# A change to a kernel

A Trainium2 kernel in Tile. Each change is traced through the code before it is run; then its result is given, and at the end why.

## The inputs

From the reference program:

~~~python
D_MODEL = 1024
BATCH = 1
SEQ = 2048
DEPTH = 2
N_MIXERS = 2
N_LAYERS_A = (DEPTH + 1) // 2
N_LAYERS_B = DEPTH // 2
MIX_WIDTH = D_MODEL
CONV_WIDTH = 3
CONV_GROUPS = 8
POOL_WINDOWS = (2, 4, 8, 16)
N_POOL_GROUPS = len(POOL_WINDOWS)
POOL_GROUP_DIM = MIX_WIDTH // N_POOL_GROUPS
PLE_DIM = 256
EPS = 1e-6
kernel_name = "hybrid_shortconv_pool_ple_trunk"
_drawn_inputs = setup_inputs
def setup_inputs(seed: int = 0) -> dict:
    key = jax.random.key(seed)
    ks = jax.random.split(key, 16)
    f32 = jnp.float32
    E, D, G = MIX_WIDTH, D_MODEL, POOL_GROUP_DIM
    nrm = lambda k, shape, fan_in: jax.random.normal(k, shape, f32) * (fan_in ** -0.5)
    gain = lambda k, shape: 1.0 + 0.02 * jax.random.normal(k, shape, f32)
    return {
        "x": jax.random.normal(ks[0], (BATCH, SEQ, D), f32),
        "p": jax.random.normal(ks[1], (DEPTH, BATCH, SEQ, PLE_DIM), f32),
        "norm_mix": gain(ks[2], (DEPTH, D)),
        "a_w_in": nrm(ks[3], (N_LAYERS_A, D, 4 * E), D),
        "a_w_conv": nrm(ks[4], (N_LAYERS_A, CONV_WIDTH, E), CONV_WIDTH),
        "a_w_out": nrm(ks[5], (N_LAYERS_A, E, D), E),
        "b_w_in": nrm(ks[6], (N_LAYERS_B, D, 2 * E), D),
        "b_w_grp": nrm(ks[7], (N_LAYERS_B, N_POOL_GROUPS, G, G), G),
        "b_scale": gain(ks[8], (N_LAYERS_B, E)),
        "b_w_out": nrm(ks[9], (N_LAYERS_B, E, D), E),
        "ple_norm": gain(ks[10], (DEPTH, D)),
        "ple_w_gate": nrm(ks[11], (DEPTH, D, D), D),
        "ple_w_proj": nrm(ks[12], (DEPTH, PLE_DIM, D), PLE_DIM),
        "final_norm": gain(ks[13], (D,)),
    }
def setup_inputs(seed=0):
    import zlib
    import numpy as np
    out = dict(_drawn_inputs(seed))
    spreads = {}
    factors = {'b_scale': 25.352, 'ple_norm': 29.417, 'final_norm': 7.523}
    for name, (base, spread) in spreads.items():
        noise = np.random.default_rng([zlib.crc32(name.encode()), seed]).standard_normal(out[name].shape)
        drawn = base * np.exp(spread * noise) if base else spread * noise
        out[name] = __import__('jax').numpy.asarray(drawn.astype(out[name].dtype))
    for name, factor in factors.items():
        out[name] = (out[name] * factor).astype(out[name].dtype)
    return out
~~~

## The kernel

This version passes the check below. Lines that stand in the diff are not repeated here, as marked.

~~~python
from contextlib import ExitStack
import concourse.bass as bass
import concourse.tile as tile
from concourse import mybir
from concourse._compat import with_exitstack
from concourse.bass_utils import run_bass_kernel_spmd as _run
from concourse.masks import make_identity
F32 = mybir.dt.float32
BF16 = mybir.dt.bfloat16
F32R = mybir.dt.float32r
AF = mybir.ActivationFunctionType
ALU = mybir.AluOpType
P = 128
D = 1024
S = 2048
T = 512
KT = D // P
NCH = S // T
PLE = 256
EPS = 1e-6
WINDOWS = (2, 4, 8, 16)
HALO = 15
G_MIX, G_PLE, G_FIN, C_CONV, C_SCALE, C_INV = 0, 16, 32, 40, 64, 72
NPAR = C_INV + HALO
W_AIN = 0
W_AOUT = 32
W_GATE = (40, 50)
W_BZ = 60
W_BOUT = 68
W_UT = 76
# ... lines 31 to 50 stand in the diff
    def wtile():
        return wk.tile([P, 528], F32, tag="wk", name="wk")
    par_sb = const.tile([P, NPAR], F32, name="par_sb")
    nc.sync.dma_start(out=par_sb, in_=par)
    def pcol(c):
        return par_sb[:, c:c + 1]
    ident2 = const.tile([P, 2, P], F32, name="ident2")
    for b in range(2):
        make_identity(nc, ident2[:, b, :])
    fold8 = const.tile([P, 8, 64], F32, name="fold8")
    for b in range(8):
        nc.gpsimd.tensor_tensor(out=fold8[:, b, :], in0=ident2[:, 0, 0:64], in1=ident2[:, 1, 64:128], op=ALU.add)
    ones_f = const.tile([P, 1], F32, name="ones_f")
    nc.vector.memset(ones_f, 1.0)
    ones_s = const.tile([P, P], F32, name="ones_s")
    nc.vector.memset(ones_s, 1.0)
    ones_r = const.tile([P, P], F32R, name="ones_r")
    nc.vector.tensor_copy(out=ones_r, in_=ones_s)
    nhalf = const.tile([P, 8], F32, name="nhalf")
    nc.vector.memset(nhalf, -0.5)
    uh = const.tile([P, KT, 2], F32, name="uh")
    nc.vector.memset(uh, 0.0)
# ... lines 73 to 84 stand in the diff
            eng.tensor_tensor(out=lo[:, c], in0=raw[:, c], in1=hi[:, c].bitcast(F32), op=ALU.subtract)
        return hi, lo
# ... lines 87 to 122 stand in the diff
        order += [("w", W_BOUT + i) for i in range(8)]
        order += gate_order(1, ch)
    loaded = []
    pos = [0]
# ... lines 127 to 136 stand in the diff
        w = loaded[pos[0]]
        pos[0] += 1
        return w
    def mm(ps, w, col, act, first, last):
        wh, wl = w[0][:, col:col + P], w[1][:, col:col + P]
        ah, al = act
        nc.tensor.matmul(out=ps, lhsT=wh, rhs=ah, start=first, stop=False)
        nc.tensor.matmul(out=ps, lhsT=wh, rhs=al, start=False, stop=False)
        nc.tensor.matmul(out=ps, lhsT=wl, rhs=ah, start=False, stop=last)
    hooks = []
    def nop(*_):
        pass
    def psum():
        return pm.tile([P, T], F32, tag="mm", name="mm")
    def dense_w(w, a, c0=0, c1=T, ps=None):
        ps = psum() if ps is None else ps
        for k in range(KT):
            mm(ps, w, k * P, (a[k][:, 0, c0:c1], a[k][:, 1, c0:c1]), k == 0, k == KT - 1)
        if hooks:
            hooks.pop(0)()
        return ps
    def dense(key, a):
        return dense_w(next_granule(key), a)
    def new_act():
        return acts.tile([P, 2, T], F32R, tag="act", name="act")
    def split_act(y):
        a = new_act()
        nc.scalar.copy(out=a[:, 0, :], in_=y)
        nc.vector.tensor_tensor(out=a[:, 1, :], in0=y, in1=a[:, 0, :].bitcast(F32), op=ALU.subtract)
        return a
    def split_scaled(h, gcol):
        a = new_act()
        nc.scalar.activation(out=a[:, 0, :], in_=h, func=AF.Copy, scale=pcol(gcol))
        nc.vector.scalar_tensor_tensor(out=a[:, 1, :], in0=h, scalar=pcol(gcol), in1=a[:, 0, :].bitcast(F32),
                                       op0=ALU.mult, op1=ALU.subtract)
        return a
    class Stat:
        def __init__(self, n=T):
            self.cols = n
            self.nb = n // P
            self.acc = st.tile([P, T], F32, tag="acc", name="acc")
            self.n = 0
            self.rb = None
        def add(self, h, eng=None, sq_eng=None):
            acc = self.acc[:, :self.cols]
            if self.n == 0:
                nc.scalar.activation(out=acc, in_=h, func=AF.Square)
            else:
                sq = wtile()[:, :self.cols]
                if sq_eng is None:
                    nc.scalar.activation(out=sq, in_=h, func=AF.Square)
                else:
                    sq_eng.tensor_tensor(out=sq, in0=h, in1=h, op=ALU.mult)
                (eng or nc.gpsimd).tensor_tensor(out=acc, in0=acc, in1=sq, op=ALU.add)
            self.n += 1
        def fin1(self):
            hi = st.tile([P, T], F32R, tag="dg", name="acc_hi")
            nc.scalar.copy(out=hi, in_=self.acc)
            lo = st.tile([P, T], F32R, tag="dg", name="acc_lo")
            nc.vector.tensor_tensor(out=lo, in0=self.acc, in1=hi.bitcast(F32), op=ALU.subtract)
            tot = pst.tile([P, 8, 64], F32, tag="st", name="tot")
            for i, part in enumerate((hi, lo)):
                nc.tensor.matmul(out=tot.rearrange("p a b -> p (a b)"), lhsT=ones_r, rhs=part,
                                 start=i == 0, stop=i == 1)
            own = wtile()[:, :T].rearrange("p (a b) -> p a b", b=64)
            nc.vector.tensor_tensor(out=own, in0=tot, in1=fold8, op=ALU.mult)
            ms = st.tile([P, 8], F32, tag="ms8", name="ms8")
            nc.vector.tensor_reduce(out=ms, in_=own, axis=mybir.AxisListType.X, op=ALU.add)
            nc.vector.tensor_scalar(out=ms, in0=ms, scalar1=1.0 / D, scalar2=EPS, op0=ALU.mult, op1=ALU.add)
            r = st.tile([P, 8], F32, tag="r8", name="r8")
            nc.gpsimd.tensor_tensor(out=r, in0=ms, in1=nhalf, op=ALU.pow)
            rs = st.tile([P, 8], F32R, tag="rs", name="rs")
            nc.vector.tensor_copy(out=rs, in_=r)
            nc.vector.tensor_tensor(out=rs[64:, :], in0=r[64:, :], in1=rs[64:, :].bitcast(F32), op=ALU.subtract)
            self.dg = st.tile([P, 8, 64], F32R, tag="dg", name="dg")
            nc.vector.tensor_tensor(out=self.dg, in0=fold8, in1=rs.bitcast(F32).unsqueeze(2).to_broadcast([P, 8, 64]),
                                    op=ALU.mult)
        def fin2(self):
            bc = pst.tile([P, T], F32, tag="st", name="bc")
            nc.tensor.matmul(out=bc, lhsT=ones_r, rhs=self.dg.rearrange("p a b -> p (a b)"), start=True, stop=True)
            self.rb = st.tile([P, T], F32, tag="rb", name="rb")
            nc.scalar.copy(out=self.rb, in_=bc)
        def fin_fast(self):
            nb = self.nb
            tot = pst.tile([P, T], F32, tag="st", name="tot")
            for b in range(nb):
                nc.tensor.matmul(out=tot[:, b:b + 1], lhsT=self.acc[:, b * P:(b + 1) * P], rhs=ones_f,
                                 start=True, stop=True)
            ms = st.tile([P, 4], F32, tag="ms", name="ms")
            nc.vector.tensor_scalar(out=ms[:, :nb], in0=tot[:, 0:nb], scalar1=1.0 / D, scalar2=EPS,
                                    op0=ALU.mult, op1=ALU.add)
            r = st.tile([P, 4], F32, tag="r", name="r")
            nc.gpsimd.tensor_tensor(out=r[:, :nb], in0=ms[:, :nb], in1=nhalf[:, :nb], op=ALU.pow)
            dg = st.tile([P, 4, P], F32, tag="dg", name="dg")
            nc.vector.tensor_tensor(out=dg[:, :nb, :], in0=ident2[:, :nb, :],
                                    in1=r[:, :nb].unsqueeze(2).to_broadcast([P, nb, P]), op=ALU.mult)
            bc = pst.tile([P, T], F32, tag="st", name="bc")
            nc.tensor.matmul(out=bc[:, :self.cols], lhsT=ones_s, rhs=dg[:, :nb, :].rearrange("p a b -> p (a b)"),
                             start=True, stop=True)
            return bc[:, :self.cols]
    def load_x(ch):
        hs = []
        for k in range(KT):
            h = hp.tile([P, T], F32, tag="h", name="h")
            nc.sync.dma_start(out=h, in_=xT[ch, :, k, :])
            hs.append(h)
        return hs
    def norm_tile(h, k, rb, eng):
# ... lines 245 to 257 stand in the diff
                for c in range(2):
# ... lines 259 to 317 stand in the diff
        held = []
        for j in range(KT):
            held.append((j, dense(("comb", j), a), dense(("w", W_BZ + j), a)))
            if s.rb is None:
                continue
            for args in held:
                ys.append(mixer_b_tile(ch, s.rb, *args))
                extra(args[0])
            held = []
        return ys
    def mixer_b_tile(ch, rb, j, q_ps, z_ps):
        w = WINDOWS[j // 2]
        q = wtile()
        nc.gpsimd.tensor_copy(out=q[:, 0:HALO], in_=qh[:, j, :])
        nc.vector.tensor_tensor(out=q[:, HALO:HALO + T], in0=q_ps, in1=rb, op=ALU.mult)
        if ch + 1 < NCH:
            nc.gpsimd.tensor_copy(out=qh[:, j, :], in_=q[:, T:T + HALO])
        end = HALO + T
        cur, step = q, 1
        while step < w:
            lo = HALO - (w - 2 * step)
            nxt = wtile()
            nc.vector.tensor_tensor(out=nxt[:, lo:end], in0=cur[:, lo:end], in1=cur[:, lo - step:end - step],
                                    op=ALU.add)
            cur, step = nxt, 2 * step
        d = wtile()
        lo = 0
        if ch == 0:
            lo = w - 1
            nc.vector.tensor_tensor(out=d[:, 0:lo], in0=cur[:, HALO:HALO + lo], in1=par_sb[:, C_INV:C_INV + lo],
                                    op=ALU.mult)
            nc.vector.tensor_tensor(out=d[:, 0:lo], in0=d[:, 0:lo], in1=q[:, HALO:HALO + lo], op=ALU.subtract)
        nc.vector.scalar_tensor_tensor(out=d[:, lo:T], in0=cur[:, HALO + lo:end], scalar=1.0 / w,
                                       in1=q[:, HALO + lo:end], op0=ALU.mult, op1=ALU.subtract)
        z = wtile()
        nc.vector.tensor_tensor(out=z[:, :T], in0=z_ps, in1=rb, op=ALU.mult)
        sg = wtile()
        nc.scalar.activation(out=sg[:, :T], in_=z[:, :T], func=AF.Sigmoid)
        nc.vector.tensor_tensor(out=z[:, :T], in0=z[:, :T], in1=sg[:, :T], op=ALU.mult)
# ... lines 357 to 370 stand in the diff
        if 2 * n <= T:
            both = pm.tile([P, 2, n], F32, tag="mm", name="mm")
            g_ps, p_ps = both[:, 0, :], both[:, 1, :]
        else:
            g_ps, p_ps = psum(), psum()
        dense_w(w, a, c0, c1, g_ps)
        for i in range(2):
            mm(p_ps, wp, ((k % 4) * 2 + i) * P, (pt[0][:, i * T + c0:i * T + c1], pt[1][:, i * T + c0:i * T + c1]),
               i == 0, i == 1)
        return g_ps, p_ps
    def gate_out(g_ps, p_ps, h, rb, c0, c1):
        t = wtile()[:, :c1 - c0]
        nc.vector.tensor_tensor(out=t, in0=g_ps, in1=rb[:, c0:c1], op=ALU.mult)
        nc.scalar.activation(out=t, in_=t, func=AF.Sigmoid)
        nc.vector.tensor_tensor(out=t, in0=p_ps, in1=t, op=ALU.mult)
        nc.vector.tensor_tensor(out=h[:, c0:c1], in0=h[:, c0:c1], in1=t, op=ALU.add)
    def gate(layer, ch, a, hs, s_in, next_gain, extra):
        hooks.extend([s_in.fin1, s_in.fin2])
        s = Stat()
        nxt = []
        pt = next_granule(("p", layer * NCH + ch))
        base = W_GATE[layer]
# ... lines 393 to 399 stand in the diff
            for kk, g_ps, p_ps in held:
                gate_out(g_ps, p_ps, hs[kk], s_in.rb, 0, T)
                if next_gain is not None:
                    nxt.append(split_scaled(hs[kk], next_gain + kk))
                s.add(hs[kk])
                extra(kk)
            held = []
        return nxt, s
    def scale_out(ch, hs, rb, k, c0, c1):
        nc.vector.scalar_tensor_tensor(out=hs[k][:, c0:c1], in0=hs[k][:, c0:c1], scalar=pcol(G_FIN + k), in1=rb,
                                       op0=ALU.mult, op1=ALU.mult)
        nc.sync.dma_start(out=out[ch, :, k, c0:c1], in_=hs[k][:, c0:c1])
    def finals(ch, hs, s):
        def last():
            s.fin2()
            for k in range(KT):
                scale_out(ch, hs, s.rb, k, 0, T)
        return [s.fin1, nop, last]
    def gate_last(layer, ch, a, hs, s_in):
        hooks.extend([s_in.fin1, s_in.fin2])
        pt = next_granule(("p", layer * NCH + ch))
        base = W_GATE[layer]
        half = T // 2
        ss = [Stat(half), Stat(half)]
        held, ws, wps = [], {}, {}
        seq = []
        for i in range(KT + LAG):
            if i < KT:
                seq.append((i, 0))
            if i >= LAG:
                seq.append((i - LAG, 1))
        def finish(hf):
            c0, c1 = hf * half, (hf + 1) * half
            on_pool = (1, 3)
            for k in on_pool:
                nc.scalar.activation(out=hs[k][:, c0:c1], in_=hs[k][:, c0:c1], func=AF.Copy, scale=pcol(G_FIN + k))
            bc = ss[hf].fin_fast()
            rb = st.tile([P, T], F32, tag="rb", name="rb")
            nc.scalar.copy(out=rb[:, :half], in_=bc)
            for q in range(2):
                o = acts.tile([P, 4, half], F32, tag="act", name="o")
                for i in range(4):
                    k = 4 * q + i
                    if k in on_pool:
                        nc.gpsimd.tensor_tensor(out=o[:, i, :], in0=hs[k][:, c0:c1], in1=rb[:, :half], op=ALU.mult)
                    else:
                        nc.vector.scalar_tensor_tensor(out=o[:, i, :], in0=hs[k][:, c0:c1], scalar=pcol(G_FIN + k),
                                                       in1=bc, op0=ALU.mult, op1=ALU.mult)
                if q == 0:
                    nc.sync.dma_start(out=out[ch, :, 0:4, c0:c1], in_=o)
                else:
                    for i in range(0, 4, 2):
                        nc.sync.dma_start(out=out[ch, :, 4 + i:6 + i, c0:c1], in_=o[:, i:i + 2, :])
# ... lines 453 to 459 stand in the diff
            if s_in.rb is None:
                continue
            for kk, h2, g_ps, p_ps in held:
                b0, b1 = h2 * half, (h2 + 1) * half
                gate_out(g_ps, p_ps, hs[kk], s_in.rb, b0, b1)
                ss[h2].add(hs[kk][:, b0:b1], nc.vector)
                if kk == KT - 1:
                    finish(h2)
            held = []
    warm = pst.tile([P, T], F32, tag="st", name="warm")
    wsrc = wk.tile([P, T], BF16, tag="wk", name="wsrc")
# ... lines 471 to 515 stand in the diff
    import concourse.bacc as bacc
    (x, p, norm_mix, a_w_in, a_w_conv, a_w_out, b_w_in, b_w_grp, b_scale, b_w_out,
     ple_norm, ple_w_gate, ple_w_proj, final_norm) = (
        np.asarray(t) for t in (x, p, norm_mix, a_w_in, a_w_conv, a_w_out, b_w_in, b_w_grp, b_scale, b_w_out,
                                ple_norm, ple_w_gate, ple_w_proj, final_norm))
    def chunks(t, nk):
        return t.reshape(NCH, T, nk, P).transpose(0, 3, 2, 1)
    def granules(w):
        n = w.shape[1] // P
# ... lines 525 to 531 stand in the diff
        parts += [granules(ple_w_gate[i]), proj]
    parts += [granules(b_w_in[0][:, D:]), granules(b_w_out[0])]
    parts += [b_w_in[0][:, :D].T.reshape(KT, P, D),
              b_w_grp[0].reshape(2, 2, 2, P, 256).transpose(0, 3, 1, 2, 4).reshape(2, P, D)]
    wts = np.concatenate(parts, axis=0)
    def cols(v):
        return v.reshape(-1, P).T
    inv = np.broadcast_to((1.0 / np.arange(1, HALO + 1)).astype(np.float32), (P, HALO))
    par = np.concatenate([cols(norm_mix), cols(ple_norm), cols(final_norm), cols(a_w_conv[0]), cols(b_scale[0]), inv],
                         axis=1)
    nc = bacc.Bacc("TRN2", target_bir_lowering=False, num_devices=1, dynamic_dma_scratch_size=1024)
    arrays, aps = {}, []
    for name, arr in (("xT", xT), ("pT", pT), ("wts", wts), ("par", par)):
        arr = np.ascontiguousarray(arr)
        arrays[f"in_{name}_dram"] = arr
        aps.append(nc.dram_tensor(f"in_{name}_dram", arr.shape, F32, kind="ExternalInput").ap())
    aps.append(nc.dram_tensor("out_0_dram", (NCH, P, KT, T), F32, kind="ExternalOutput").ap())
    with tile.TileContext(nc, schedule_with_timeline_sim=True) as tc:
        trunk_kernel(tc, *aps)
    r = _run(nc, [arrays], core_ids=[0])
    o = r.results[0]["out_0_dram"]
    return np.ascontiguousarray(o.transpose(0, 3, 2, 1)).reshape(1, S, D)
~~~

## The check

Each version is built for the chip and then run in the instruction-level simulator with its race detector on. The run must end, and the outputs must be finite and agree with the reference within bounds. A version can fail by a data race, a semaphore race, a deadlock, NaN or inf, wrong values, a read of memory that it has not written, or a refusal by the build. The simulator fills memory that was never written with NaN and refuses most reads of bytes that still belong to an earlier tile. Tile gives a tile its slot at its first write; tiles of one tag take their slots in the order in which the code first writes them, while other ready work may be reordered; a deadlock over slots is found when the kernel is built. The race detector takes semaphore waits and drains, with what follows from them, as order. Queue order serves between TensorE's matmuls and transposes, except in the row-tile case below; on another engine it does not order a compute instruction's write after an earlier compute instruction's read, whatever the distance. It also counts as data races, when nothing orders them, two engines on one PSUM bank and 32-partition quadrant, reads included; two matmuls from different row tiles of one tiling mode into one bank and quadrant; and two Pool instructions in which different Q7 cores both read or both write the same 16 partitions, the cores being counted from each operand's start partition. A wait on an engine's compute instruction covers its earlier compute instructions. Most reads of SBUF or PSUM bytes last written under another tensor's name are refused, padding included.

## Change 1, to the kernel above

~~~diff
--- before.py
+++ after.py
@@ -31,20 +31,19 @@
 W_GRP = 84
 LOOK = 3
 NWARM = 10
-FOLD_AT = {7: 2, 15: 3}
+FOLD_AT = {1: 2, 5: 3}
+HK = D // 2
 LAG = 3
 @with_exitstack
 def trunk_kernel(ctx: ExitStack, tc: tile.TileContext, xT, pT, wts, par, out):
     nc = tc.nc
     const = ctx.enter_context(tc.tile_pool(name="const", bufs=1))
-    wring = ctx.enter_context(tc.tile_pool(name="wring", bufs=5))
-    wproj = ctx.enter_context(tc.tile_pool(name="wproj", bufs=1))
-    rawp = ctx.enter_context(tc.tile_pool(name="rawp", bufs=3))
-    acts = ctx.enter_context(tc.tile_pool(name="acts", bufs=16))
-    hp = ctx.enter_context(tc.tile_pool(name="hp", bufs=16))
-    wk = ctx.enter_context(tc.tile_pool(name="wk", bufs=12))
+    wring = ctx.enter_context(tc.tile_pool(name="wring", bufs=4))
+    rawp = ctx.enter_context(tc.tile_pool(name="rawp", bufs=4))
+    acts = ctx.enter_context(tc.tile_pool(name="acts", bufs=28))
+    hp = ctx.enter_context(tc.tile_pool(name="hp", bufs=10))
+    wk = ctx.enter_context(tc.tile_pool(name="wk", bufs=10))
     st = ctx.enter_context(tc.tile_pool(name="st", bufs=2))
-    wcp = ctx.enter_context(tc.tile_pool(name="wcp", bufs=2))
     pm = ctx.enter_context(tc.tile_pool(name="pm", bufs=7, space=bass.MemoryType.PSUM))
     pst = ctx.enter_context(tc.tile_pool(name="pst", bufs=1, space=bass.MemoryType.PSUM))
     dram = ctx.enter_context(tc.tile_pool(name="dram", bufs=1, space=bass.MemoryType.DRAM))
@@ -73,12 +72,13 @@
     qh = const.tile([P, KT, HALO], F32, name="qh")
     nc.vector.memset(qh, 0.0)
     wcomb = [dram.tile([P, KT, P], F32, name=f"wcomb{j}", tag=f"wcomb{j}") for j in range(KT)]
+    y_dram = [dram.tile([P, T], F32, name=f"ydr{j}", tag=f"ydr{j}") for j in range(2 * KT)]
     def load_raw(raw, src, parts=1):
         n = D // parts
         for i in range(parts):
             nc.sync.dma_start(out=raw[:, i * n:(i + 1) * n], in_=src[:, i * n:(i + 1) * n])
-    def split_raw(raw, hi, lo, parts=1, eng=nc.vector):
-        n = D // parts
+    def split_raw(raw, hi, lo, parts=1, eng=nc.vector, n=D):
+        n = n // parts
         for i in range(parts):
             c = slice(i * n, (i + 1) * n)
             nc.scalar.copy(out=hi[:, c], in_=raw[:, c])
@@ -87,36 +87,60 @@
     def wpair(pool, tag):
         w = pool.tile([P, 2, D], F32R, tag=tag, name="w")
         return w[:, 0, :], w[:, 1, :]
-    PLACE = {"proj": (wproj, "wproj"), "proj2": (wproj, "wproj"), "p": (wproj, "pt"), "pt": (wproj, "pt")}
+    sums = {}
+    def load_sums(pair, part):
+        if part == 0:
+            raw1 = rawp.tile([P, D], F32, tag="raw", name="raw")
+            load_raw(raw1, wts[W_AIN + 2 * pair])
+            raw2 = rawp.tile([P, D], F32, tag="raw", name="raw")
+            load_raw(raw2, wts[W_AIN + 2 * pair + 1])
+            sums[pair] = raw1, raw2
+            return split_raw(raw1, *wpair(wring, "w"))
+        raw1, raw2 = sums[pair][:2]
+        if part == 1:
+            s12 = rawp.tile([P, D], F32, tag="raw", name="s12")
+            nc.vector.tensor_tensor(out=s12[:, :HK], in0=raw2[:, :HK], in1=raw2[:, HK:], op=ALU.add)
+            nc.vector.tensor_tensor(out=s12[:, HK:], in0=s12[:, :HK], in1=raw1[:, :HK], op=ALU.subtract)
+            sums[pair] = raw1, raw2, s12
+            return split_raw(s12, *wpair(wring, "w"))
+        if part == 2:
+            s34 = rawp.tile([P, D], F32, tag="raw", name="s34")
+            nc.vector.tensor_tensor(out=s34[:, :HK], in0=raw1[:, :HK], in1=raw2[:, :HK], op=ALU.subtract)
+            nc.vector.tensor_tensor(out=s34[:, HK:], in0=raw1[:, HK:], in1=sums[pair][2][:, HK:], op=ALU.subtract)
+            return split_raw(s34, *wpair(wring, "w"))
+        hi, lo = wpair(wring, "w")
+        split_raw(raw2[:, HK:], hi[:, :HK], lo[:, :HK], n=HK)
+        return hi, lo
     def load_granule(key):
+        kind, idx = key
+        if kind == "sum":
+            return load_sums(*idx)
         raw = rawp.tile([P, D], F32, tag="raw", name="raw")
-        kind, idx = key
         if kind == "comb":
             load_raw(raw, wcomb[idx].rearrange("p k e -> p (k e)"))
         else:
             load_raw(raw, pT[idx] if kind == "p" else wts[idx])
-        if kind == "proj3":
+        if kind in ("p", "pt"):
             hi, lo = (new_act().rearrange("p a t -> p (a t)") for _ in range(2))
         else:
-            hi, lo = wpair(*PLACE.get(kind, (wring, "w")))
+            hi, lo = wpair(wring, "w")
         return split_raw(raw, hi, lo)
     order = []
-    def proj_kind(h, layer, ch):
-        return "proj" if h == 0 else "proj3" if (layer, ch) == (1, NCH - 1) else "proj2"
     def gate_order(layer, ch):
         base = W_GATE[layer]
         r = [("p", layer * NCH + ch)]
         for h in range(2):
-            r += [(proj_kind(h, layer, ch), base + 8 + h)] + [("w", base + 4 * h + o) for o in range(4)]
+            r += [("pt", base + 8 + h)] + [("w", base + 4 * h + o) for o in range(4)]
         return r
     for ch in range(NCH):
-        for i in range(32):
-            order.append(("w", W_AIN + i))
+        if ch % 2 == 0:
+            order += [("sum", (i, part)) for i in range(16) for part in range(4)]
+        for i in range(8):
+            order.append(("w", W_AOUT + i))
             if ch == 0 and i in FOLD_AT:
                 g = FOLD_AT[i]
                 order += [("pt", W_GRP + 1)] if g == 2 else []
                 order += [("w", W_UT + 2 * g), ("w", W_UT + 2 * g + 1)]
-        order += [("w", W_AOUT + i) for i in range(8)]
         order += gate_order(0, ch)
         for j in range(KT):
             order += [("comb", j), ("w", W_BZ + j)]
@@ -127,10 +151,7 @@
     look = [LOOK]
     def prefetch(upto):
         while len(loaded) < len(order) and len(loaded) <= upto:
-            nk = order[len(loaded)]
-            if nk[0] == "proj2" and len(loaded) > pos[0]:
-                break
-            loaded.append(load_granule(nk))
+            loaded.append(load_granule(order[len(loaded)]))
     def next_granule(key):
         prefetch(pos[0] + look[0])
         assert order[pos[0]] == key, (order[pos[0]], key)
@@ -245,13 +266,9 @@
         hn = wtile()[:, :T]
         eng.tensor_tensor(out=hn, in0=h, in1=rb, op=ALU.mult)
         return split_scaled(hn, G_MIX + k)
-    def fold(g, wg, u, pool, tag):
+    def fold(g, wg, u):
         for half in range(2):
-            if pool is hp:
-                sb = [pool.tile([P, 4, P], F32, tag=tag, name="wc") for _ in range(2)]
-            else:
-                both = pool.tile([P, 2, 4, P], F32, tag=tag, name="wc")
-                sb = [both[:, i, :, :] for i in range(2)]
+            both = rawp.tile([P, 2, 4, P], F32, tag="raw", name="wc")
             for kk in range(4):
                 k = half * 4 + kk
                 ps = pm.tile([P, 2, P], F32, tag="mm", name="mm")
@@ -259,59 +276,109 @@
                     col = ((g % 2) * 2 + c) * PLE
                     mm(ps.rearrange("p a b -> p (a b)"), u[c], k * P,
                        (wg[0][:, col:col + PLE], wg[1][:, col:col + PLE]), c == 0, c == 1)
-                if pool is hp:
-                    nc.scalar.copy(out=sb[0][:, kk, :], in_=ps[:, 0, :])
-                    nc.vector.tensor_copy(out=sb[1][:, kk, :], in_=ps[:, 1, :])
+                nc.scalar.copy(out=both[:, :, kk, :], in_=ps)
+            for i in range(2):
+                nc.sync.dma_start(out=wcomb[2 * g + i][:, half * 4:half * 4 + 4, :], in_=both[:, i, :, :])
+    def product(ps, w, col, x, first):
+        for kk in range(4):
+            mm(ps, w, col + kk * P, (x[kk][:, 0, :], x[kk][:, 1, :]), first and kk == 0, kk == 3)
+    def copied(ps):
+        c = wtile()[:, :T]
+        nc.scalar.copy(out=c, in_=ps)
+        return c
+    def added(ps, c):
+        o = wtile()[:, :T]
+        nc.vector.tensor_tensor(out=o, in0=ps, in1=c, op=ALU.add)
+        return o
+    def pair_of(i, X):
+        pa, pb = psum(), psum()
+        w = next_granule(("sum", (i, 0)))
+        product(pa, w, 0, X["x11"], True)
+        product(pb, w, HK, X["x21"], True)
+        c1 = copied(pa)
+        m1 = added(pb, c1)
+        w = next_granule(("sum", (i, 1)))
+        product(pa, w, HK, X["t2"], False)
+        c2 = copied(pa)
+        pc = psum()
+        product(pc, w, 0, X["t1"], True)
+        c5 = copied(pc)
+        w = next_granule(("sum", (i, 2)))
+        product(pa, w, 0, X["t3"], False)
+        n2 = added(pa, c5)
+        product(pc, w, HK, X["x22"], False)
+        m2 = added(pc, c2)
+        w = next_granule(("sum", (i, 3)))
+        product(pa, w, 0, X["t4"], False)
+        if hooks:
+            hooks.pop(0)()
+        return m1, m2, pa, n2
+    def mixer_a(sc, X):
+        ys = []
+        for j in range(KT):
+            cs1, cs2, v1, v2 = pair_of(2 * j, X)
+            us = []
+            for t, (c, v) in enumerate(((cs1, v1), (cs2, v2))):
+                u = wtile()
+                nc.gpsimd.tensor_copy(out=u[:, 0:2], in_=uh[:, j, :] if t == 0 else us[0][:, T:T + 2])
+                nc.vector.tensor_tensor(out=u[:, 2:2 + T], in0=v, in1=c, op=ALU.mult)
+                us.append(u)
+            if sc == 0:
+                nc.gpsimd.tensor_copy(out=uh[:, j, :], in_=us[1][:, T:T + 2])
+            cvs = []
+            for u in us:
+                cv = wtile()
+                nc.scalar.activation(out=cv[:, :T], in_=u[:, 0:T], func=AF.Copy, scale=pcol(C_CONV + j))
+                for t in (1, 2):
+                    nc.vector.scalar_tensor_tensor(out=cv[:, :T], in0=u[:, t:t + T],
+                                                   scalar=pcol(C_CONV + 8 * t + j),
+                                                   in1=cv[:, :T], op0=ALU.mult, op1=ALU.add)
+                cvs.append(cv)
+            z1, z2, b1, b2 = pair_of(2 * j + 1, X)
+            for t, (z, b) in enumerate(((z1, b1), (z2, b2))):
+                cv = cvs[t][:, :T]
+                zs = wtile()[:, :T]
+                nc.scalar.activation(out=zs, in_=z, func=AF.Sigmoid)
+                nc.vector.tensor_tensor(out=zs, in0=z, in1=zs, op=ALU.mult)
+                nc.vector.tensor_tensor(out=cv, in0=cv, in1=zs, op=ALU.mult)
+                if t == 0:
+                    y = hp.tile([P, T], F32, tag="h", name="y")
+                    nc.vector.tensor_tensor(out=y, in0=b, in1=cv, op=ALU.mult)
+                    ys.append(y)
                 else:
-                    nc.scalar.copy(out=both[:, :, kk, :], in_=ps)
-            for i in range(2):
-                nc.sync.dma_start(out=wcomb[2 * g + i][:, half * 4:half * 4 + 4, :], in_=sb[i])
-    def mixer_a(ch, a, s=None):
-        ys = []
-        wg = None
-        if s is not None:
-            hooks.extend([s.fin1, s.fin2])
-        for j in range(KT):
-            c_ps = dense(("w", W_AIN + 4 * j), a)
-            v_ps = dense(("w", W_AIN + 4 * j + 1), a)
-            c_sb = wtile()
-            u = wtile()
-            nc.gpsimd.tensor_copy(out=u[:, 0:2], in_=uh[:, j, :])
-            if s is None:
-                nc.scalar.copy(out=c_sb[:, :T], in_=c_ps)
-            else:
-                nc.vector.tensor_tensor(out=c_sb[:, :T], in0=c_ps, in1=s.rb, op=ALU.mult)
-                nc.gpsimd.tensor_tensor(out=c_sb[:, :T], in0=c_sb[:, :T], in1=s.rb, op=ALU.mult)
-            nc.vector.tensor_tensor(out=u[:, 2:2 + T], in0=v_ps, in1=c_sb[:, :T], op=ALU.mult)
-            if ch + 1 < NCH:
-                nc.gpsimd.tensor_copy(out=uh[:, j, :], in_=u[:, T:T + 2])
-            cv = wtile()
-            nc.scalar.activation(out=cv[:, :T], in_=u[:, 0:T], func=AF.Copy, scale=pcol(C_CONV + j))
-            for t in (1, 2):
-                nc.vector.scalar_tensor_tensor(out=cv[:, :T], in0=u[:, t:t + T], scalar=pcol(C_CONV + 8 * t + j),
-                                               in1=cv[:, :T], op0=ALU.mult, op1=ALU.add)
-            if s is not None:
-                nc.gpsimd.tensor_tensor(out=cv[:, :T], in0=cv[:, :T], in1=s.rb, op=ALU.mult)
-            z_ps = dense(("w", W_AIN + 4 * j + 2), a)
-            zs = wtile()
-            if s is None:
-                nc.scalar.activation(out=zs[:, :T], in_=z_ps, func=AF.Sigmoid)
-                nc.vector.tensor_tensor(out=zs[:, :T], in0=z_ps, in1=zs[:, :T], op=ALU.mult)
-            else:
-                z = wtile()
-                nc.vector.tensor_tensor(out=z[:, :T], in0=z_ps, in1=s.rb, op=ALU.mult)
-                nc.scalar.activation(out=zs[:, :T], in_=z[:, :T], func=AF.Sigmoid)
-                nc.vector.tensor_tensor(out=zs[:, :T], in0=z[:, :T], in1=zs[:, :T], op=ALU.mult)
-            b_ps = dense(("w", W_AIN + 4 * j + 3), a)
-            y = wtile()
-            nc.vector.tensor_tensor(out=y[:, :T], in0=b_ps, in1=cv[:, :T], op=ALU.mult)
-            nc.vector.tensor_tensor(out=y[:, :T], in0=y[:, :T], in1=zs[:, :T], op=ALU.mult)
-            ys.append(split_act(y[:, :T]))
-            g = FOLD_AT.get(4 * j + 3) if ch == 0 else None
-            if g is not None:
-                wg = next_granule(("pt", W_GRP + 1)) if g == 2 else wg
-                fold(g, wg, [next_granule(("w", W_UT + 2 * g + i)) for i in range(2)], wcp, "wc")
+                    nc.vector.tensor_tensor(out=cv, in0=b, in1=cv, op=ALU.mult)
+                    nc.sync.dma_start(out=y_dram[sc * KT + j], in_=cv)
         return ys
+    def later_half(sc, j):
+        y = wtile()[:, :T]
+        nc.sync.dma_start(out=y, in_=y_dram[sc * KT + j])
+        return split_act(y)
+    NAMES = ("x11", "x21", "t2", "x22", "t1", "t3", "t4")
+    def combos(n11, n12, n21, n22):
+        yield split_act(n11)
+        yield split_act(n21)
+        nc.vector.tensor_tensor(out=n12, in0=n22, in1=n12, op=ALU.subtract)
+        nc.vector.tensor_tensor(out=n11, in0=n12, in1=n11, op=ALU.add)
+        yield split_act(n11)
+        yield split_act(n22)
+        nc.vector.tensor_tensor(out=n22, in0=n22, in1=n11, op=ALU.subtract)
+        yield split_act(n22)
+        yield split_act(n12)
+        nc.vector.tensor_tensor(out=n21, in0=n21, in1=n11, op=ALU.subtract)
+        yield split_act(n21)
+    def normed(x, k, rb, eng):
+        n = wtile()[:, :T]
+        nc.scalar.activation(out=n, in_=x, func=AF.Copy, scale=pcol(G_MIX + k))
+        eng.tensor_tensor(out=n, in0=n, in1=rb, op=ALU.mult)
+        return n
+    def load_one(ch, k):
+        h = hp.tile([P, T], F32, tag="h", name="h")
+        nc.sync.dma_start(out=h, in_=xT[ch, :, k, :])
+        return h
+    def build(X, sc, kk, rbs, eng):
+        n = [[normed(load_one(2 * sc + t, 2 * kk + r), 2 * kk + r, rbs[t], eng) for t in range(2)] for r in range(2)]
+        for name, op in zip(NAMES, combos(n[0][0], n[0][1], n[1][0], n[1][1])):
+            X[name].append(op)
     def mixer_b(ch, a, s, extra):
         ys = []
         hooks.extend([s.fin1, nop, s.fin2])
@@ -357,14 +424,19 @@
         nc.vector.scalar_tensor_tensor(out=d[:, :T], in0=d[:, :T], scalar=pcol(C_SCALE + j), in1=z[:, :T],
                                        op0=ALU.mult, op1=ALU.mult)
         return split_act(d[:, :T])
-    def mixer_out(base, ys, hs, layer):
+    def mixer_out(base, ys, hs, layer, folds=False):
         s = Stat()
         a = []
+        wg = None
         for k in range(KT):
             ps = dense(("w", base + k), ys)
             nc.vector.tensor_tensor(out=hs[k], in0=ps, in1=hs[k], op=ALU.add)
             a.append(split_scaled(hs[k], G_PLE + 8 * layer + k))
             s.add(hs[k], nc.vector if k == KT - 1 else nc.gpsimd)
+            if folds and k in FOLD_AT:
+                g = FOLD_AT[k]
+                wg = next_granule(("pt", W_GRP + 1)) if g == 2 else wg
+                fold(g, wg, [next_granule(("w", W_UT + 2 * g + i)) for i in range(2)])
         return a, s
     def gate_mm(w, wp, pt, a, k, c0, c1):
         n = c1 - c0
@@ -393,7 +465,7 @@
         held = []
         for k in range(KT):
             if k % 4 == 0:
-                wp = next_granule((proj_kind(k // 4, layer, ch), base + 8 + k // 4))
+                wp = next_granule(("pt", base + 8 + k // 4))
             held.append((k,) + gate_mm(next_granule(("w", base + k)), wp, pt, a, k, 0, T))
             if s_in.rb is None:
                 continue
@@ -453,7 +525,7 @@
         for k, hf in seq:
             if hf == 0:
                 if k % 4 == 0:
-                    wps[k // 4] = next_granule((proj_kind(k // 4, layer, ch), base + 8 + k // 4))
+                    wps[k // 4] = next_granule(("pt", base + 8 + k // 4))
                 ws[k] = next_granule(("w", base + k))
             c0, c1 = hf * half, (hf + 1) * half
             held.append((k, hf) + gate_mm(ws[k], wps[k // 4], pt, a, k, c0, c1))
@@ -471,45 +543,76 @@
     nc.vector.memset(wsrc, 1.0)
     for i in range(NWARM):
         nc.tensor.matmul(out=warm, lhsT=wsrc[:, :P], rhs=wsrc, start=True, stop=True)
-    raw_g = rawp.tile([P, D], F32, tag="raw", name="raw")
-    raws = [acts.tile([P, D], F32, tag="act", name="rawu") for _ in range(4)]
-    load_raw(raw_g, wts[W_GRP], 2)
-    load_raw(raws[0], wts[W_UT], 2)
-    for i in (1, 2, 3):
-        load_raw(raws[i], wts[W_UT + i], 2)
-    wg = split_raw(raw_g, *wpair(wproj, "wproj"), parts=2)
-    u = [split_raw(raws[0], *wpair(wring, "w"), parts=2)]
-    u.append(split_raw(raws[1], *wpair(wring, "w"), parts=2))
-    fold(0, wg, u, acts, "act")
-    u = [split_raw(raws[i], *wpair(wring, "w"), parts=2) for i in (2, 3)]
+    x0 = []
+    stats = []
+    for t in range(2):
+        stats.append(Stat())
+        for k in range(KT):
+            i = t * KT + k
+            if i < 10:
+                x = hp.tile([P, T], F32, tag="h", name="x")
+            else:
+                x = wtile()[:, :T]
+            nc.sync.dma_start(out=x, in_=xT[t, :, k, :])
+            x0.append(x)
+        for k in range(KT):
+            stats[t].add(x0[t * KT + k], nc.vector)
+    wg = load_granule(("pt", W_GRP))
+    us = [load_granule(("w", W_UT + i)) for i in range(2)]
+    fold(0, wg, us)
+    us = [load_granule(("w", W_UT + 2 + i)) for i in range(2)]
+    for t in range(2):
+        stats[t].fin1()
+        stats[t].fin2()
+    fold(1, wg, us)
+    X = {name: [] for name in NAMES}
     prefetch(0)
-    hs = load_x(0)
-    prefetch(1)
-    fold(1, wg, u, hp, "h")
-    a = [split_scaled(hs[k], G_MIX + k) for k in range(KT)]
-    s0 = Stat()
-    for k in range(KT):
-        s0.add(hs[k], sq_eng=nc.gpsimd)
-    for ch in range(NCH):
-        more = ch + 1 < NCH
-        ys = mixer_a(ch, a, s0 if ch == 0 else None)
-        a, s = mixer_out(W_AOUT, ys, hs, 0)
-        a, s = gate(0, ch, a, hs, s, G_MIX + 8, nop)
-        if more:
-            nhs = load_x(ch + 1)
-            ns = Stat()
-        ys = mixer_b(ch, a, s, (lambda j: ns.add(nhs[j])) if more else nop)
-        if more:
-            hooks.extend([nop, ns.fin1, nop, ns.fin2])
-        a, s = mixer_out(W_BOUT, ys, hs, 1)
-        if not more:
-            look[0] = 1
-            gate_last(1, ch, a, hs, s)
-            break
-        na = []
-        _, s = gate(1, ch, a, hs, s, None, lambda k: na.append(norm_tile(nhs[k], k, ns.rb, nc.gpsimd)))
-        hooks.extend(finals(ch, hs, s))
-        hs, a = nhs, na
+    for t in range(2):
+        for k in range(KT):
+            x = x0[t * KT + k]
+            nc.scalar.activation(out=x, in_=x, func=AF.Copy, scale=pcol(G_MIX + k))
+            (nc.vector if t == 0 else nc.gpsimd).tensor_tensor(out=x, in0=x, in1=stats[t].rb, op=ALU.mult)
+    gens = [combos(x0[2 * kk], x0[KT + 2 * kk], x0[2 * kk + 1], x0[KT + 2 * kk + 1]) for kk in range(4)]
+    for name in NAMES:
+        for g in gens:
+            X[name].append(next(g))
+    for sc in range(2):
+        ya = mixer_a(sc, X)
+        ys = [split_act(y) for y in ya]
+        for t in range(2):
+            ch = 2 * sc + t
+            more = ch + 1 < NCH
+            turn = (sc, t) == (0, 1)
+            hs = load_x(ch)
+            a, s = mixer_out(W_AOUT, ys, hs, 0, ch == 0)
+            a, s = gate(0, ch, a, hs, s, G_MIX + 8, nop)
+            nstats = []
+            def gather(j):
+                if j % 4 == 0:
+                    nstats.append(Stat())
+                for i in range(2):
+                    nstats[-1].add(load_one(2 + j // 4, 2 * (j % 4) + i))
+            ys = mixer_b(ch, a, s, gather if turn else nop)
+            if turn:
+                hooks.extend([nstats[0].fin1, nop, nstats[0].fin2, nstats[1].fin1, nop, nstats[1].fin2])
+            a, s = mixer_out(W_BOUT, ys, hs, 1)
+            if not more:
+                look[0] = 1
+                gate_last(1, ch, a, hs, s)
+                break
+            nys = []
+            X = {name: [] for name in NAMES}
+            def ahead(k):
+                if not turn:
+                    nys.append(later_half(sc, k))
+                elif k in (3, 5):
+                    build(X, 1, (k - 3) // 2, [n.rb for n in nstats], nc.gpsimd)
+            _, s = gate(1, ch, a, hs, s, None, ahead)
+            hooks.extend(finals(ch, hs, s))
+            ys = nys
+            if turn:
+                for kk in (2, 3):
+                    build(X, 1, kk, [n.rb for n in nstats], nc.gpsimd)
 def kernel(x, p, norm_mix, a_w_in, a_w_conv, a_w_out, b_w_in, b_w_grp, b_scale, b_w_out,
            ple_norm, ple_w_gate, ple_w_proj, final_norm):
     import numpy as np
@@ -525,7 +628,8 @@
         return w.reshape(KT, P, n, P).transpose(2, 1, 0, 3).reshape(n, P, D)
     xT = chunks(x[0], KT)
     pT = np.stack([chunks(p[i, 0], 2) for i in range(2)]).reshape(2 * NCH, P, 2 * T)
-    ain = granules(a_w_in[0]).reshape(4, KT, P, D)
+    evens = [0, 2, 4, 6, 1, 3, 5, 7]
+    ain = granules(a_w_in[0]).reshape(4, KT, P, KT, P)[:, :, :, evens].reshape(4, KT, P, D)
     parts = [ain[[1, 2, 3, 0]].transpose(1, 0, 2, 3).reshape(32, P, D), granules(a_w_out[0])]
     for i in range(2):
         proj = ple_w_proj[i].reshape(2, P, 2, 4, P).transpose(2, 1, 3, 0, 4).reshape(2, P, D)
~~~

### Trace

1. Hunks in order.
- Pools: `wring` 5 to 4, `rawp` 3 to 4, `acts` 16 to 28, `hp` 16 to 10, `wk` 12 to 10. `wproj` and `wcp` are gone, and `st` stays at `bufs=2`.
- `y_dram`: 16 DRAM tiles. `split_raw` gains `n`.
- `load_sums`: four weight granules per pair in tags `raw` and `w`. `p`/`pt` granules now take two `act` tiles each. The order list gets `sum` keys, and the folds move into `mixer_out`.
- `fold` uses a `raw` tile. `product`, `pair_of` and the new `mixer_a` work on pairs of chunks, with three `mm` banks.
- `combos`, `normed`, `load_one`, `build`: seven operand lists of four tiles each.
- The main loop has two super-chunks of two chunks each, with new stats and hooks. The host permutes the `ain` columns to evens then odds.

2. SBUF bytes per partition: `wring` 4×8192 = 32768, `rawp` 4×4096 = 16384, `acts` 28×4096 = 114688, `hp` 10×2048 = 20480, `wk` 10×2112 = 21120. `st` is 2×(3×2048 + 5×32) = 12608. `const` is 352+1024+2048+32+512+512+32+64+480 = 5056. The sum is 223104. The old pools give 219136 by the same count. The Trainium skill's SBUF page gives 224 KiB active, 229376 bytes, and the kernel sets the DMA scratch to 1024, which leaves 228352. It fits.

3. Does the product scheme hold? `s12` holds raw2a+raw2b in its first half and that minus raw1a in its second. `s34` holds raw1a−raw2a, then raw1b−s12b. The accumulations without `start` follow one `start=True` in the same bank, each on its own `mm` tile. `pa` is read by `copied` between groups and the tile dependency orders this. The partial sums use the bits left set, so later products add. Nothing is reset in between.

4. Operands: `added` reads one PSUM input and one SBUF input. `u` takes `v` from `pa` (PSUM) or `n2` (SBUF), times an SBUF tile. Pool ops touch only SBUF tiles, `uh`, `us`, `x` and `rb` among them. All are legal.

5. `acts` in `mixer_a`: X holds 7×4 = 28, every slot. At `next_granule(("sum", (15, 3)))` the prefetch reaches `("pt", W_GRP+1)`, which wants two `act` tiles. The `x11` tiles were last read in the first product of pair 15, so those slots come free without needing the new granule. No cycle here.

6. `hp` with 10 slots: `load_x(1)` wants 8 while chunk 0's `hs` holds 8 until `last` runs at the third dense of `mixer_out`. The loads of `hs[2..7]` wait. The denses for k = 0, 1, 2 need only `ys`, the adds for k = 0, 1 have the two spare slots, and `scale_out` then frees the rest. The stores come later in code on the sync queue, but ready work may pass a load that has no slot. This closes.

7. Tag `wk`: the start holds 6 `x0` tiles of 10. `mixer_a` peaks at about 2 `cvs` plus 5 products plus temporaries, and each earlier tile is freed by earlier code. `raw`: raw1, raw2, `s12` and `s34` are four, freed in order. Both close.

8. `acc` in the turn (ch = 1): `nstats[0]` and `nstats[1]` hold both slots. `mixer_out`'s own `s.add` at k = 0 comes after `hooks.pop(0)()` ran `nstats[0].fin1`, which last reads that `acc`. `nstats[1].acc` goes at k = 3. Two are live at most.

9. `rb` in the turn. Each `fin2` does `self.rb = st.tile([P, T], F32, tag="rb", name="rb")` then `nc.scalar.copy(out=self.rb, in_=bc)`. The tag has 2 slots.
- `mixer_b`'s `s.rb` is last read by its eighth `mixer_b_tile`, so it is free before long.
- In `mixer_out(W_BOUT, ...)` for ch = 1 the six hooks pop at k = 0..5: `nstats[0].fin2` at k = 2 writes B, and `nstats[1].fin2` at k = 5 writes C. Both slots are now B and C.
- `gate(1, 1, ...)` appends `[s_in.fin1, s_in.fin2]` to an empty list. The second dense (k = 1) pops `fin2`, whose scalar copy is the first write of a third `rb`, D.

10. Who frees B or C? Their readers are `build(X, 1, kk, [n.rb for n in nstats], nc.gpsimd)` for kk = 0, 1 inside `ahead` at k = 3 and 5, and for kk = 2, 3 after `gate` returns. In `normed`, `eng.tensor_tensor(out=n, in0=n, in1=rb, ...)` reads B for t = 0 and C for t = 1, in every build. So D waits for all four builds, or at least for all reads of one of the two.

11. Can the builds run ahead of D, since ready work may be reordered? Their data (x tiles, B, C) does not depend on the gate. But `normed` starts with `n = wtile()[:, :T]`, tag `wk`, and tiles of one tag are first written in code order. Earlier in code stands `gate_out` for kk = 0: `t = wtile()[:, :c1 - c0]`, first written by `nc.vector.tensor_tensor(out=t, in0=g_ps, in1=rb[:, c0:c1], ...)` with `rb` = `s_in.rb` = D. That write needs D, and so every `wk` tile of the builds stands behind D.

12. The circle: D's copy waits for a slot of B or C. Those wait for the last `normed` reads, whose `wk` tiles wait for `t` of `gate_out`, and that waits for D. No engine order or timing enters, so it holds on every schedule. Would the old loop have met it? There only `ns.rb` was live beside `s_in.rb`, two tiles for two slots. The start of the new code also has just two, `stats[0].rb` and `stats[1].rb`, both read before the next `fin2`.

13. Remaining places. In `gate_last`, loading w[i+1] waits for w[i−3], whose reader `(i-3, 1)` needs only loaded weights. `y_dram` tiles are written in `mixer_a` before `later_half` reads them under the same names. The host column order matches `x0[2*kk]` and `x0[2*kk+1]`. No further fault appears.

14. Weighing: the one fault found is the third live `rb` in a two-slot tag, certain and met when the kernel is scheduled, before any simulation. Forecast: the build reports a deadlock over slots in the last gate of chunk 1.

Verdict before the run: it deadlocks (chance of passing: 4 in 100).

### Result

The version deadlocked.

~~~text
DeadlockException: Deadlock detected!
Tile h_7162 (needed by I-7163, InstDMACopy from kernel.py::376) is waiting for a slot of tag 'h' (without tag= or offset=, a tile's tag is its name) of pool 'hp' (bufs=10); all of that tag's slots are held by h_5081, h_5083, h_5085, h_5087, h_5089, h_5091, h_5093, h_5095, h_7152, h_7157.
Tile rb_7040 (needed by I-7041, InstTensorCopy from kernel.py::239) is waiting for a slot of tag 'rb' (without tag= or offset=, a tile's tag is its name) of pool 'st' (bufs=2); all of that tag's slots are held by rb_6720, rb_6855.
Tile mm_7113 (needed by I-7138, InstMatmult from kernel.py::164) is waiting for a slot of tag 'mm' (without tag= or offset=, a tile's tag is its name) of pool 'pm' (bufs=7); all of that tag's slots are held by mm_6955, mm_6956, mm_7012, mm_7013, mm_7067, mm_7068, mm_7112.
Tile w_7251 (needed by I-7252, InstTensorCopy from kernel.py::84) is waiting for a slot of tag 'w' (without tag= or offset=, a tile's tag is its name) of pool 'wring' (bufs=4); all of that tag's slots are held by w_7064, w_7109, w_7199, w_7204.
Tile raw_7554 (needed by I-7555, InstDMACopy from kernel.py::79) is waiting for a slot of tag 'raw' (without tag= or offset=, a tile's tag is its name) of pool 'rawp' (bufs=4); all of that tag's slots are held by raw_7247, raw_7249, s12_7339, s34_7385.
If the tiles on a line above must be live at the same time, raise bufs= for their tag or give some of them another tag.
  line 653, in kernel: with tile.TileContext(nc, schedule_with_timeline_sim=True) as tc:
~~~

## Trying a fix

Steps 9 to 12 found this. `rb_7040` is D, the copy in the last gate of chunk 1; holders `rb_6720` and `rb_6855` are B and C, kept for the builds. Three tiles need three slots. The waiting `h`, `mm`, `w` and `raw` tiles stand behind D.

~~~diff
--- before.py
+++ after.py
@@ -45,4 +45,5 @@
     wk = ctx.enter_context(tc.tile_pool(name="wk", bufs=10))
     st = ctx.enter_context(tc.tile_pool(name="st", bufs=2))
+    rbp = ctx.enter_context(tc.tile_pool(name="rbp", bufs=3))
     pm = ctx.enter_context(tc.tile_pool(name="pm", bufs=7, space=bass.MemoryType.PSUM))
     pst = ctx.enter_context(tc.tile_pool(name="pst", bufs=1, space=bass.MemoryType.PSUM))
@@ -236,5 +237,5 @@
             bc = pst.tile([P, T], F32, tag="st", name="bc")
             nc.tensor.matmul(out=bc, lhsT=ones_r, rhs=self.dg.rearrange("p a b -> p (a b)"), start=True, stop=True)
-            self.rb = st.tile([P, T], F32, tag="rb", name="rb")
+            self.rb = rbp.tile([P, T], F32, tag="rb", name="rb")
             nc.scalar.copy(out=self.rb, in_=bc)
         def fin_fast(self):
@@ -507,5 +508,5 @@
                 nc.scalar.activation(out=hs[k][:, c0:c1], in_=hs[k][:, c0:c1], func=AF.Copy, scale=pcol(G_FIN + k))
             bc = ss[hf].fin_fast()
-            rb = st.tile([P, T], F32, tag="rb", name="rb")
+            rb = rbp.tile([P, T], F32, tag="rb", name="rb")
             nc.scalar.copy(out=rb[:, :half], in_=bc)
             for q in range(2):
~~~

Three slots hold B, C and D together, and every later `rb` follows their last readers. One slot more costs 2048 bytes: 223104 becomes 225152, below 228352, whereas `st` at three buffers would reach 229408. The `act` tag is tight during the first two builds, at 14 gate tiles plus 14 operand tiles for 28 slots. The second half was never scheduled, so a hidden slot circle or a wrong value remains the risk. Chance of passing: 84 in 100.

The patched version stopped with an error in the simulator.

~~~text
RuntimeError: I-637: start=False matmul into mm_585 outside an open accumulation group in that PSUM bank (none started, already stopped, or the data belongs to another group): missing start=True?
~~~

### A second try, on top of the first

The first cure held: the build ended and the `rb` circle is gone. It had hidden a second fault. The message refuses I-637, a `start=False` matmul into `mm_585`. In `product`, `mm` gets `kk == 3` as `last`, so its third matmul sets `stop` and closes the group. `pair_of` then reuses the bank with `first` False: `pa` for `t2`, `t3` and `t4`, `pc` for `x22`. The tile is likely the first `pa`. Trace step 3 counted only one start and written-bits. Keeping the groups open would leave `copied` and `added` reading unfinished groups, of which no shown run says that the simulator takes it. Each of the seven products therefore gets its own started and stopped group, and VectorE adds the running sums. All four calls are mended.

~~~diff
--- before.py
+++ after.py
@@ -300,19 +300,25 @@
         m1 = added(pb, c1)
         w = next_granule(("sum", (i, 1)))
-        product(pa, w, HK, X["t2"], False)
-        c2 = copied(pa)
+        p6 = psum()
+        product(p6, w, HK, X["t2"], True)
+        c2 = added(p6, c1)
         pc = psum()
         product(pc, w, 0, X["t1"], True)
         c5 = copied(pc)
         w = next_granule(("sum", (i, 2)))
-        product(pa, w, 0, X["t3"], False)
-        n2 = added(pa, c5)
-        product(pc, w, HK, X["x22"], False)
-        m2 = added(pc, c2)
+        p7 = psum()
+        product(p7, w, 0, X["t3"], True)
+        c7 = added(p7, c2)
+        n2 = added(c7, c5)
+        p3 = psum()
+        product(p3, w, HK, X["x22"], True)
+        m2 = added(p3, added(c2, c5))
         w = next_granule(("sum", (i, 3)))
-        product(pa, w, 0, X["t4"], False)
+        p4 = psum()
+        product(p4, w, 0, X["t4"], True)
+        v1 = added(p4, c7)
         if hooks:
             hooks.pop(0)()
-        return m1, m2, pa, n2
+        return m1, m2, v1, n2
     def mixer_a(sc, X):
         ys = []
~~~

Every group now has one start and one stop, and is read only after its stop. The sums are P1+P2, P1+P6+P5+P3, P1+P6+P7 plus the `t4` product, and P1+P6+P7+P5, as before. Each of the seven `mm` tiles of a pair has a reader soon after its product. Tag `wk` peaks at about eight live tiles of ten, two `cvs` included. What remains is a race or a wrong value that no run has reached yet. Chance of passing: 85 in 100.

The patched version passed the check.

The run confirms that the build ends and the simulator takes both repairs together; the patched version was not run on a chip. The patch cures both faults for the check. It gives up part of the change: running sums no longer accumulate in PSUM, so each pair takes seven `mm` tiles instead of three and VectorE adds more. Whether groups left open until their last product would pass was not tested.

## Why change 1 failed

The first fault is decided by the stated rule that tiles of one tag are first written in code order: a tile that waits for a slot must not stand, through another tag, in front of the readers that would free it. The old loop had only `ns.rb` beside `s_in.rb`, which two slots served.

The second fault is a rule of the simulator, shown by the first try's run: a `start=False` matmul, issued as `mm` issues it here, needs an accumulation group that is still open in its bank. In `dense_w` one group runs from `k == 0` to `k == KT - 1` and stops once, and the old kernel passed the check. The change made `product` stop at each fourth step and yet go on in the same bank. By the Trainium skill's PSUM page the last-matmul flag has no observable effect on hardware, so written-bits alone, as step 3 used them, do not predict this refusal. By that page the bits stay set until the next first matmul in that bank and quadrant, so the second repair meets a rule of the simulator and not a fault shown for a chip.

On a chip. The build stops while the instructions are being ordered, so no program exists and nothing reaches a chip.

The trace in hindsight. The forecast was right about the deadlock. Steps 9 to 12 decided it, and the byte total in step 2, the hook counts in step 9 and the two live `acc` tiles in step 8 hold.

Step 3 accepted accumulation with `start=False` after `stop`. The build took that, but the simulator refused it once the deadlock was gone, so step 13's "No further fault appears" does not stand for the check, and the "one fault found" of step 14 was not the only one. Step 6 relied on ready stores passing loads that wait for a slot; with three `rb` slots the build ended, so no circle remained there.

To carry over. When a change keeps more tiles of a tag alive across a stage that makes its own, count the live tiles of that tag against `bufs` at the place where the new one is first written. Then check whether the readers that would free a slot sit behind it through the code order of another tag. Where a bank is accumulated into by several calls, follow `stop` as well as `start`: a deadlock found in the build can hide a refusal in the simulator.
